# A change to a kernel

A Trainium2 kernel in raw Bass. Each change is traced through the code before it is run; then its result is given, and at the end why.

## The inputs

From the reference program:

~~~python
D_MODEL = 1024
BATCH = 1
SEQ = 256
DEPTH = 1
SSD_EXPAND = 2
D_INNER = SSD_EXPAND * D_MODEL
SSD_HEAD_DIM = 64
SSD_HEADS = D_INNER // SSD_HEAD_DIM
SSD_GROUPS = 8
SSD_STATE = 128
SSD_CONV = 5
SSD_CHUNK = 128
CONV_DIM = D_INNER + 2 * SSD_GROUPS * SSD_STATE
ATTN_HEAD_DIM = 64
ATTN_Q_HEADS = D_MODEL // ATTN_HEAD_DIM
ATTN_KV_HEADS = 4
ATTN_WIDTH = ATTN_Q_HEADS * ATTN_HEAD_DIM
KV_WIDTH = ATTN_KV_HEADS * ATTN_HEAD_DIM
WINDOW = 128
BLOCK = 128
N_BUCKETS = 32
MAX_DISTANCE = 128
D_FF = 4 * D_MODEL
EPS = 1e-6
IN_SPLITS = (D_INNER, CONV_DIM, 2 * SSD_HEADS, ATTN_WIDTH, KV_WIDTH, KV_WIDTH, 2 * D_MODEL)
N_IN = sum(IN_SPLITS)
GRID_W = 64
N_HEADS = 8
HEAD_DIM = 64
ATTN_WIDTH_2 = N_HEADS * HEAD_DIM
CONV_WIDTH = D_MODEL // 2
CONV_K = 3
WIN_ROWS_MAX = 8
WIN_COLS = 16
Q_COL_BLOCK = 16
KEY_COL_SPAN = 32
D_FF_2 = 4 * D_MODEL
NEG_INF = -1e30
PROJ_SPLITS = [ATTN_WIDTH_2, ATTN_WIDTH_2, ATTN_WIDTH_2, CONV_WIDTH, CONV_WIDTH, CONV_WIDTH, D_MODEL]
def setup_inputs(seed=0):
    out = dict(first_inputs(seed))
    for name, value in second_inputs(seed + 1).items():
        if name != "x":
            out[name + "_2"] = value
    return out
def setup_inputs(seed=0):
    import zlib
    import numpy as np
    out = dict(_drawn_inputs(seed))
    spreads = {}
    factors = {'attn_sink': 8.0,
     'norm1_g_2': 4.884,
     'q_norm_g_2': 64.0,
     'k_norm_g_2': 64.0,
     'norm2_g_2': 35.408,
     'rpb_2': 8.0}
    for name, (base, spread) in spreads.items():
        noise = np.random.default_rng([zlib.crc32(name.encode()), seed]).standard_normal(out[name].shape)
        drawn = base * np.exp(spread * noise) if base else spread * noise
        out[name] = __import__('jax').numpy.asarray(drawn.astype(out[name].dtype))
    for name, factor in factors.items():
        out[name] = (out[name] * factor).astype(out[name].dtype)
    return out
~~~

## The kernel

This version passes the check below. Parts that the changes do not touch are left out, as marked.

~~~python
import math
from contextlib import ExitStack
import concourse.bass as bass
from concourse import mybir
F32 = mybir.dt.float32
F32R = mybir.dt.float32r
I32 = mybir.dt.int32
ALU = mybir.AluOpType
ACT = mybir.ActivationFunctionType
AX_X = mybir.AxisListType.X
P = 128
TOK = 256
RT = TOK // P
D = 1024
EPS = 1e-6
NEG = -1e30
D_INNER = 2048
HEADS = 32
GROUPS = 8
PER_GROUP = HEADS // GROUPS
GW = D_INNER // GROUPS
# ... lines 22 to 33 left out
RPB_ROWS, RPB_COLS = 15, 31
GRID_W = 64
# ... lines 36 to 38 left out
AHEAD = 2
# ... lines 40 to 48 left out
S_GATE = 31
S_AO = 39
S_SO = 43
S_WO = 51
S_MI = 55
S_MO = 71
S_Q2 = 87
# ... lines 56 to 66 left out
SLOTS = 147
# ... lines 68 to 72 left out
PARAM_AT = {}
# ... lines 74 to 92 left out
    for name, first, form, count in STRETCHES:
        assert first == len(table)
        before = sum(row[0] == name for row in table)
# ... lines 96 to 104 left out
def build(nc, w_stream, w_dt, x_in, params_in, table_in, onehot_in, gate_bias_in, post_in, rpb_in,
# ... lines 106 to 108 left out
    with ctx:
        base = (nc.sbuf_base + 31) // 32 * 32
        def at(name, shape, offset, dt=F32):
            return nc.alloc_sbuf_tensor_at(name, shape, dt, offset=base + offset)
# ... lines 113 to 120 left out
        def param(name):
            first, width = PARAM_AT[name]
# ... lines 123 to 125 left out
        tri = param("tri").rearrange("p (m k) -> p m k", m=4)
# ... lines 127 to 162 left out
        bc = at("bc", [P, 16, TOK], 116736)
# ... lines 164 to 169 left out
        zg_half = [at(f"zg{i}", [P, RT, D], home) for i, home in enumerate((167776, 175968))]
        def xtok(rows, first, count):
            return xtok_half[first // D][:, rows, first % D:first % D + count]
        def zg(rows, first, count):
            return zg_half[first // D][:, rows, first % D:first % D + count]
        all_rows = slice(0, RT)
# ... lines 176 to 184 left out
        prob_t1 = [at(f"prob_t1_{i}", [P, RT, 4, P], 124928 + 4096 * i) for i in range(2)]
        onehot = at("onehot", [33, REL_W], 133120)
        table = at("table", [33, Q_HEADS], 135168)
        rel_row = at("rel_row", [Q_HEADS, REL_W], 137216)
# ... lines 189 to 197 stand in the diff
        cum_hi = at("cum_hi", [P, 4, P], 178016, F32R)
        cum_lo = at("cum_lo", [P, 4, P], 180064)
        cum_sign = at("cum_sign", [P, 4, P], 182112)
        cum = at("cum", [P, 4, P], 198496)
        cum_l = [at("cum_l0", [P, 2, PER_GROUP, P], 194400, F32R), at("cum_l1", [P, 2, PER_GROUP, P], 202592, F32R)]
        cum_s = [at("cum_s0", [P, 4, P], 206688, F32R), at("cum_s1", [P, 4, P], 155712, F32R)]
        state = at("state", [P, 2, GW], 208736)
        x_state = at("x_state", [P, 2, GW], 210784)
# ... lines 206 to 230 left out
        ps = ctx.enter_context(nc.psum_tensor("ps", [P, 8, 512], F32))
        def sem(name):
            return ctx.enter_context(nc.semaphore(name))
        landed = [sem(f"piece_landed{i}") for i in range(RAW_RING)]
        hi_ready, lo_ready, piece_done = sem("hi_ready"), sem("lo_ready"), sem("piece_done")
        half_landed, half_lo = sem("half_landed"), sem("half_lo")
        quarter_hi = [sem(f"quarter_hi{i}") for i in range(2)]
        warm_ready = sem("warm_ready")
        filled = [sem(f"bank_filled{b}") for b in range(8)]
        drained = [sem(f"bank_drained{b}") for b in range(8)]
        act_chain, dve_chain = sem("act_chain"), sem("dve_chain")
        x_landed = [sem(f"x_landed{r}") for r in range(RT)]
        first_params_landed, params_landed, rel_landed = (
            sem("first_params_landed"), sem("params_landed"), sem("rel_landed"))
        row_one, rel_saved, bias1_landed = sem("row_one"), sem("rel_saved"), sem("bias1_landed")
        pads_zero, a_ready = sem("pads_zero"), sem("a_ready")
        ssq_ready, meansq_ready, root_ready = sem("ssq_ready"), sem("meansq_ready"), sem("root_ready")
        hn_ready, turned_hi, x_ready = sem("hn_ready"), sem("turned_hi"), sem("x_ready")
        tile_hi = sem("tile_hi")
        dt_neg, dt_exp, adt_ready, state_scaled = sem("dt_neg"), sem("dt_exp"), sem("adt_ready"), sem("state_scaled")
        negmax_ready, exp_ready, prob_ready, ot_hi_ready = (
# ... lines 252 to 257 stand in the diff
        adt_wide_ready, cum_hi_ready, tables_ready, cum_s_ready = (
            sem("adt_wide_ready"), sem("cum_hi_ready"), sem("tables_ready"), sem("cum_s_ready"))
        gated, gsq_ready, gmean_ready, groot_ready, y_normed = (
            sem("gated"), sem("gsq_ready"), sem("gmean_ready"), sem("groot_ready"), sem("y_normed"))
        gate_bias_landed, gate_bias_second, gate_bias_rest, gate_ready = (
            sem("gate_bias_landed"), sem("gate_bias_second"), sem("gate_bias_rest"), sem("gate_ready"))
        mixed_ready, post_landed = sem("mixed_ready"), sem("post_landed")
        lows_out, square_ready, ff_hi_ready, ff_ready = (
            sem("lows_out"), sem("square_ready"), sem("ff_hi_ready"), sem("ff_ready"))
        bias2_landed, bias2_masked = sem("bias2_landed"), sem("bias2_masked")
        hsum_ready, hmean_ready, hroot_ready, qk_normed = (
            sem("hsum_ready"), sem("hmean_ready"), sem("hroot_ready"), sem("qk_normed"))
        tap2_ready, conv2_ready, co_hi_ready, co_ready = (
            sem("tap2_ready"), sem("conv2_ready"), sem("co_hi_ready"), sem("co_ready"))
        scale_ready, wide_ready = sem("scale_ready"), sem("wide_ready")
        out_saved = sem("out_saved")
        uses, fills, where = [0] * 8, [0] * 8, {}
        def ready(eng, key):
            eng.wait_ge(*where[key][2])
        def emptied(eng, key):
            eng.wait_ge(drained[where[key][0]], where[key][1] + 1)
        def drain_of(key):
            return drained[where[key][0]], 1
# ... lines 281 to 284 left out
        def _(pe):
# ... lines 286 to 309 left out
            def stream_hi_first(s):
                name, form, chunk, part, opens, closes = slots[s]
                hi, lo = w_hi[s % SPLIT_RING], w_lo[s % SPLIT_RING]
                turned_first, key = hi_first[name]
                if form == "wide":
# ... lines 315 to 334 left out
                    for i in range(4):
# ... lines 336 to 339 left out
                        if closes and i < 3:
                            ins.then_inc(*fill_of((name, chunk, i)))
# ... lines 342 to 397 left out
            def stream_q2(s):
                bank0 = 2 * pair[0]
                first_turned = 20
                for r in range(RT):
                    claim(("q2", 0, r), bank0 + r)
                    tokens = slice(r * P, r * P + P)
# ... lines 404 to 464 left out
            def stream_wide(s):
                name, form, chunk, part, opens, closes = slots[s]
# ... lines 467 to 494 left out
            def stream(s, between=None):
                name, form, chunk, part, opens, closes = slots[s]
# ... lines 497 to 681 left out
            def conv_turn(c):
                pe.wait_ge(conv_silu, c + 1)
# ... lines 684 to 698 left out
            def ssd_diagonal(g):
                claim(("y", g), 4)
                pe.wait_ge(decay_scaled, 2 * (g + 1))
                for c in range(RT):
                    for h in range(PER_GROUP):
                        o = c * GW + h * HD
                        f = g * GW + h * HD
                        ins = pe.matmul(ps[:, 4, o:o + HD], decay[g % 2][c][:, h, :], xtok(c, f, HD),
                                        start=True, stop=True)
                ins.then_inc(*fill_of(("y", g)))
            def ssd_states(g):
                claim(("state", g), 7)
                pe.wait_ge(x_state_ready, 2 * (g + 1))
                for i in range(RT):
                    ins = pe.matmul(ps[:, 7, i * GW:i * GW + GW], btok[:, 1 - i, g * P:g * P + P],
                                    x_state[:, i, :], start=True, stop=True)
                ins.then_inc(*fill_of(("state", g)))
            def ssd_decay(g, c):
                pe.wait_ge(cum_s_ready, g + 1)
                for d in range(2):
                    key = ("decay", g, c, d)
                    claim(key, 5 + d)
                    pe.matmul(ps[:, 5 + d, :], cum_s[g % 2][:, 2 * c + d, :], cum_l[c][:, d, :, :],
# ... lines 722 to 732 stand in the diff
                claim("cum", 6)
                pe.wait_ge(adt_wide_ready, 1)
                for u in range(4):
                    pe.matmul(ps[:, 6, u * P:u * P + P], adt_wide[:, u].rearrange("p q h -> p (q h)"),
                              tri[:, u % 2], start=True, stop=False)
# ... lines 738 to 740 left out
            def ssd_cb(g):
                claim(("cb", g), 7)
                for c in range(RT):
                    ins = pe.matmul(ps[:, 7, c * P:c * P + P], bc[:, g, c * P:c * P + P],
                                    bc[:, 8 + g, c * P:c * P + P], start=True, stop=True)
                ins.then_inc(*fill_of(("cb", g)))
            def ssd_across(g):
                emptied(pe, ("state", g))
                claim(("off", g), 7)
                for i in range(RT):
                    ins = pe.matmul(ps[:, 7, i * GW:i * GW + GW], bc[:, 8 + g, i * P:i * P + P],
                                    state[:, i, :], start=True, stop=True)
                ins.then_inc(*fill_of(("off", g)))
            def slot_middle(s):
                if 0 <= s - 10 < 8:
                    values1(s - 10)
                if 0 <= s - 97 < 4:
                    values2(s - 97)
                if s in TURN_AT:
# ... lines 760 to 766 stand in the diff
                    ssd_diagonal(s - 29)
                    ssd_across(s - 29)
            turn_between = {"mo": lambda: norm2_turn(0), "wo2": lambda: norm_turn(3, row_and_half)}
            pe.wait_ge(warm_ready, 1)
# ... lines 771 to 774 left out
            for s in range(SLOTS):
                name, form, chunk, part, opens, closes = slots[s]
# ... lines 777 to 828 left out
                if 0 <= s - 27 < GROUPS:
                    if s == 27:
                        pe.wait_ge(conv_silu, 8)
# ... lines 832 to 898 left out
        def _(act):
            chain = [0]
            def link(ins):
                chain[0] += 1
                ins.then_inc(act_chain, 1)
                act.wait_ge(act_chain, chain[0])
            def split_hi(s):
# ... lines 906 to 910 left out
                act.activation(split_home(s)[0][:, 0:width(s)], raw[s % RAW_RING][:, 0:width(s)],
                               ACT.Copy).then_inc(hi_ready, 1)
# ... lines 913 to 934 left out
            def mix_hi(j):
                for q in range(4):
                    ready(act, (f"mix{j}", q))
                    act.activation(ht_hi[:, 2 * q:2 * q + 2, :],
                                   ps[:, bank((f"mix{j}", q)), :].rearrange("p (a b) -> p a b", a=2),
                                   ACT.Copy).then_inc(turned_hi, 1)
# ... lines 941 to 955 left out
            def norm2_hi(r):
                for k in range(2):
                    ready(act, ("norm2", r, k))
                    for i in range(4):
                        f = 4 * k + i
                        ins = act.activation(ht_hi[:, f, r * P:r * P + P],
                                             ps[:, bank(("norm2", r, k)), i * P:i * P + P],
                                             ACT.Copy, scale=gain[:, 2, f:f + 1])
                    ins.then_inc(turned_hi, 1)
            def exps(a, logit, first, sink):
                act.wait_ge(negmax_ready, first + a + 1)
                k = a % 2
                for h in range(4):
                    ins = act.activation(logit[k][:, h, :], logit[k][:, h, :], ACT.Exp,
                                         bias=soft[:, k, 1, h:h + 1], accum_out=soft[:, k, 3, h:h + 1])
                if sink:
                    ins = act.activation(soft[:, k, 4, :], soft[:, k, 2, :], ACT.Exp)
                ins.then_inc(exp_ready, 1)
# ... lines 974 to 981 stand in the diff
                               ACT.Exp).then_inc(*drain_of(key))
            def values_hi(a):
                r, tile = a // 4, 2 * (a % 4)
                ready(act, ("a1o", a))
                act.activation(ot_hi[:, tile:tile + 2, r * P:r * P + P],
                               ps[:, 7, 0:2 * P].rearrange("p (h i) -> p h i", h=2),
                               ACT.Copy).then_inc(ot_hi_ready, 1)
            def conv_active(c):
# ... lines 990 to 992 left out
                dest = acc_of(c)[:, :, :] if c < 4 else bc[:, 4 * (c - 4):4 * (c - 4) + 4, :]
                act.activation(dest, acc_of(c)[:, :, :], ACT.Silu).then_inc(conv_silu, 1)
            def prob_out(name, a, half, prob_t):
                key = (name + "p", a, half)
                ready(act, key)
                act.activation(prob_t[a % 2][:, :, 2 * half:2 * half + 2, :],
                               ps[:, 6 + half, :].rearrange("p (j h i) -> p j h i", j=2, h=2),
                               ACT.Copy).then_inc(*drain_of(key))
            def feed_forward(name, c):
                first = 8 * (name == "mi2") + c
                for half in range(2):
                    b = 4 * (c % 2) + 2 * half
                    ready(act, (name, c, 2 * half)), ready(act, (name, c, 2 * half + 1))
                    if c or name == "mi2":
                        act.wait_ge(ff_ready, 2 * first - 1 + half)
                    act.activation(ff_sum[half][:, :, :], ps[:, b:b + 2, TOK:2 * TOK],
                                   ACT.Copy).then_inc(lows_out, 1)
                for half in range(2):
                    act.wait_ge(square_ready, 2 * first + half + 1)
                    act.activation(ff_hi[:, 4 * c + 2 * half:4 * c + 2 * half + 2, :], ff_sum[half][:, :, :],
                                   ACT.Copy).then_inc(ff_hi_ready, 1)
# ... lines 1014 to 1025 left out
            for j in range(4):
                turned_hi_gain("norm0", j, ht_hi, lambda f: gain[:, 0, f:f + 1])
                if j == 0:
                    act.wait_ge(half_landed, 16)
                    act.activation(w_hi[0][:, 512:1024], raw[0][:, 512:1024], ACT.Copy).then_inc(quarter_hi[1], 1)
                    act.wait_ge(landed[0], 16)
                    act.activation(w_hi[0][:, 1024:], raw[0][:, 1024:], ACT.Copy).then_inc(hi_ready, 1)
            split_hi(1)
            for s in range(SLOTS):
                if 0 <= s - 28 < GROUPS:
                    g = s - 28
                    key = ("cb", g)
                    ready(act, key)
                    if g:
# ... lines 1040 to 1052 stand in the diff
                    act.activation(rel_row[:, :], ps[0:Q_HEADS, 4, :], ACT.Copy).then_inc(*drain_of("rel"))
                if s == 1:
                    act.wait_ge(params_landed, 16)
                    act.activation(a_pos[:, :], param("a_log"), ACT.Exp).then_inc(a_ready, 1)
                if name == "q" and closes:
                    for half in range(2):
                        ready(act, ("q", chunk, half))
                        f = 4 * chunk + 2 * half
                        act.activation(q_t[:, f:f + 2, ::-1],
                                       ps[:, bank(("q", chunk, half)), :].rearrange("p (a b) -> p a b", a=2),
                                       ACT.Copy, scale=HD ** -0.5).then_inc(*drain_of(("q", chunk, half)))
                if name == "kv" and closes:
                    for half, dest in enumerate((k_t, v_tok)):
                        ready(act, ("kv", 0, half))
                        act.activation(dest[:, :, :],
                                       ps[:, bank(("kv", 0, half)), :].rearrange("p (a b) -> p a b", a=2),
                                       ACT.Copy).then_inc(*drain_of(("kv", 0, half)))
                if s == S_DT + 1:
                    act.wait_ge(dt_neg, 1)
                    act.activation(dtw[:, 2], dtw[:, 1], ACT.Exp).then_inc(dt_exp, 1)
                if 0 <= s - 10 < 8:
                    values_hi(s - 10)
                if s in TURN_AT:
# ... lines 1076 to 1081 left out
                    act.activation(dest, ps[:, 4, :], ACT.Copy).then_inc(*drain_of(("turn", c, 0)))
                for c in SILU_AT.get(s, ()):
                    conv_active(c)
                if s == 9:
                    ready(act, "sums")
                    act.activation(sums[:, :, :], ps[:, 7, 0:4 * HEADS].rearrange("p (a b) -> p a b", a=4),
                                   ACT.Exp).then_inc(*drain_of("sums"))
                if 0 <= s - 8 < 8:
                    exps(s - 8, logit1, 0, True)
                if name == "xbc" and closes:
# ... lines 1092 to 1099 left out
                    for half in range(2):
                        key = ("xbc", c, half)
                        ready(act, key)
                        act.activation(conv_in[k][:, 2 * half:2 * half + 2, PAD:PAD + TOK],
                                       ps[:, bank(key), :].rearrange("p (a b) -> p a b", a=2),
                                       ACT.Copy).then_inc(*drain_of(key))
# ... lines 1106 to 1114 left out
                if s == 16:
                    conv_active(0), conv_active(1)
                    emptied(act, ("z", 0, 0)), emptied(act, ("z", 0, 1))
                    act.activation(zg(all_rows, 0, 512), zg(all_rows, 0, 512), ACT.Silu).then_inc(z_first_silu, 1)
                if s == 18:
# ... lines 1120 to 1125 stand in the diff
                    for c in range(RT):
                        if g or c:
# ... lines 1128 to 1146 stand in the diff
                    act.wait_ge(gmean_ready, 1)
                    act.activation(gstat[:, 2, :], gstat[:, 1, :], ACT.Sqrt).then_inc(groot_ready, 1)
                if s == S_GATE + 7:
                    for c in range(4):
# ... lines 1151 to 1158 left out
                if s == S_MI - 1:
                    act.preload_act_table(ACT.Sqrt)
# ... lines 1161 to 1180 left out
                if name in ("q2", "k2") and closes:
# ... lines 1182 to 1184 left out
                    for r in range(RT):
# ... lines 1186 to 1192 left out
                        act.activation(ff_tmp[0][:, :], ps[:, bank(key), :],
                                       ACT.Square, scale=scale).then_inc(*drain_of(key))
# ... lines 1195 to 1197 left out
                if name == "v2" and closes:
                    for r in range(RT):
                        ready(act, ("v2", 0, r))
                        act.activation(v2[:, r, :], ps[:, bank(("v2", 0, r)), :],
                                       ACT.Copy, scale=row_scale[:, 0, r:r + 1]).then_inc(*drain_of(("v2", 0, r)))
                if s == 93:
                    for j in range(4):
                        key = ("qk", j)
                        ready(act, key)
                        act.activation(qk2_t[:, 2 * j:2 * j + 2, ::-1 if j < 2 else 1],
                                       ps[:, bank(key), :].rearrange("p (a b) -> p a b", a=2),
                                       ACT.Copy, scale=qk_gain[:, j // 2:j // 2 + 1]).then_inc(*drain_of(key))
                if 0 <= s - 95 < 4:
                    exps(s - 95, logit2, 8, False)
                if 0 <= s - 97 < 4:
# ... lines 1213 to 1215 left out
                    act.activation(o2_hi[:, 2 * g:2 * g + 2, r * P:r * P + P],
                                   ps[:, 7, 0:2 * P].rearrange("p (h i) -> p h i", h=2),
                                   ACT.Copy).then_inc(ot_hi_ready, 1)
# ... lines 1219 to 1226 left out
                if s == S_CH2 + 4:
                    act.wait_ge(conv2_ready, 1)
                    act.activation(co_hi[:, :, :], acc2[:, :, :], ACT.Copy).then_inc(co_hi_ready, 1)
                if name == "g2" and closes:
                    for r in range(RT):
# ... lines 1232 to 1236 left out
                        act.activation(gates2[:, r, chunk * 512:chunk * 512 + 512], ps[:, bank(key), :],
                                       ACT.Sigmoid, scale=row_scale[:, 0, r:r + 1]).then_inc(*drain_of(key))
# ... lines 1239 to 1249 left out
        def _(dve):
            chain = [0]
            def link(ins):
                chain[0] += 1
                ins.then_inc(dve_chain, 1)
                dve.wait_ge(dve_chain, chain[0])
            def split_lo(s):
                dve.wait_ge(hi_ready, s + 1)
                hi, lo = split_home(s)
                dve.tensor_tensor(lo[:, 0:width(s)], raw[s % RAW_RING][:, 0:width(s)], hi[:, 0:width(s)].bitcast(F32),
                                  ALU.subtract).then_inc(lo_ready, 1)
# ... lines 1261 to 1365 left out
            def softmax_sink(a):
                k, r, u = a % 2, a // 4, a % 4
                sink, at0 = param("sink"), P * (1 - r)
# ... lines 1369 to 1386 left out
            def softmax_max(name, a, logit, bias):
# ... lines 1388 to 1390 left out
                for half in range(2):
                    key = (name + "s", a, half)
                    ready(dve, key)
                    dve.scalar_tensor_tensor(logit[k][:, 2 * half:2 * half + 2, :],
                                             ps[:, 4 + half, :].rearrange("p (h j) -> p h j", h=2),
                                             HD ** -0.5, bias(half), ALU.mult,
                                             ALU.add).then_inc(*drain_of(key))
# ... lines 1398 to 1400 left out
            def values_lo(a):
                r, tiles = a // 4, slice(2 * (a % 4), 2 * (a % 4) + 2)
                dve.wait_ge(ot_hi_ready, a + 1)
                dve.tensor_tensor(ot_lo[:, tiles, r * P:r * P + P],
                                  ps[:, 7, 0:2 * P].rearrange("p (h i) -> p h i", h=2),
                                  ot_hi[:, tiles, r * P:r * P + P].bitcast(F32),
                                  ALU.subtract).then_inc(*drain_of(("a1o", a)))
            def softmax_divide(a, logit, first, sink):
                k = a % 2
                dve.wait_ge(exp_ready, first + a + 1)
# ... lines 1411 to 1435 left out
            def minus_log_dt():
# ... lines 1437 to 1451 left out
                dve.scalar_tensor_tensor(ndt[:, :, :], p, -2.0, f, ALU.mult, ALU.add).then_inc(ndt_ready, 1)
# ... lines 1453 to 1471 left out
            def per_head(values, count):
                return values.unsqueeze(2).to_broadcast([P, count, HD])
            def ssd_choose(g, c):
                ready(dve, ("decay", g, c, 0)), ready(dve, ("decay", g, c, 1))
                both = [ps[:, 5 + d, :].rearrange("p (h l) -> p h l", h=PER_GROUP) for d in range(2)]
                dve.copy_predicated(both[0], tri[:, 2].bitcast(I32).unsqueeze(1).to_broadcast([P, PER_GROUP, P]),
                                    both[1]).then_inc(*drain_of(("decay", g, c, 1)))
            def ssd_weigh(g, c):
                emptied(dve, ("decay", g, c, 0))
                if c == 0:
                    emptied(dve, ("cb", g))
                w = decay[g % 2][c]
# ... lines 1484 to 1489 stand in the diff
                for c in range(RT):
                    ins = dve.tensor_tensor(v[:, c], dt[:, c, HEADS:2 * HEADS].rearrange("p (g h) -> p g h", g=GROUPS),
                                            ps[:, 4, c * GROUPS:c * GROUPS + GROUPS].unsqueeze(2)
                                            .to_broadcast([P, GROUPS, PER_GROUP]), ALU.mult)
                ins.then_inc(*drain_of("twins"))
# ... lines 1495 to 1524 stand in the diff
                    key = ("gate", chunk, r)
                    ready(dve, key)
                    v = gates[:, r, chunk * 512:chunk * 512 + 512]
                    dve.tensor_tensor(v, ps[:, bank(key), :], v, ALU.add).then_inc(*drain_of(key))
            def decay_tables():
                dve.wait_ge(cum_hi_ready, 1)
                dve.tensor_tensor(cum_lo[:, :, :], ps[:, 6, :].rearrange("p (u l) -> p u l", u=4),
                                  cum_hi[:, :, :].bitcast(F32), ALU.subtract).then_inc(*drain_of("cum"))
                link(dve.tensor_scalar(cum_sign[:, :, :], cum_hi[:, :, :].bitcast(F32), quad[:, 0:1], None, ALU.mult))
                emptied(dve, "cum")
                link(dve.scalar_tensor_tensor(cum[:, :, :], cum_lo[:, :, :], quad[:, 1:2], cum_sign[:, :, :],
                                              ALU.mult, ALU.add))
                for c in range(RT):
                    for j in range(PER_GROUP):
# ... lines 1539 to 1541 left out
            def feed_forward(name, c):
                first = 8 * (name == "mi2") + c
                for half in range(2):
                    v = ff_sum[half]
                    dve.wait_ge(lows_out, 2 * first + half + 1)
                    for i in range(2):
                        key = (name, c, 2 * half + i)
                        dve.tensor_tensor(v[:, i, :], ps[:, bank(key), 0:TOK], v[:, i, :],
                                          ALU.add).then_inc(*drain_of(key))
# ... lines 1551 to 1553 left out
                for half in range(2):
                    dve.wait_ge(ff_hi_ready, 2 * first + half + 1)
# ... lines 1556 to 1558 left out
            def mix(j, dest, first, second):
                for r in range(RT):
                    for n in range(2):
# ... lines 1562 to 1565 left out
                        own, other = (a, b) if j == 0 else (b, a)
                        dve.tensor_tensor(own, ps[:, 2 * n + r, :], own, ALU.mult).then_inc(*drain_of(key))
                        emptied(dve, key)
                        emptied(dve, (first, n, r))
                        dve.tensor_tensor(a, a, b, ALU.add).then_inc(mixed_ready, 1)
            def gate_first(name, dest, half):
                for r in range(RT):
                    for n in range(2):
                        ready(dve, (name, n, r))
                        v = dest[:, r, half * D + n * 512:half * D + n * 512 + 512]
                        dve.tensor_tensor(v, ps[:, 2 * n + r, :], v, ALU.mult).then_inc(*drain_of((name, n, r)))
# ... lines 1577 to 1579 left out
            for kt in range(2):
                cols = slice(512 * kt, 512 * kt + 512)
# ... lines 1582 to 1585 left out
            for j in range(4):
                turned_lo_gain("norm0", j, ht_hi, ht_lo, lambda f: gain[:, 0, f:f + 1])
                if j == 0:
                    dve.wait_ge(hi_ready, 1)
                    dve.tensor_tensor(w_lo[0][:, 1024:], raw[0][:, 1024:], w_hi[0][:, 1024:].bitcast(F32),
# ... lines 1591 to 1598 stand in the diff
                    c = TURN_AT[s]
                    ready(dve, ("turn", c, 1))
                    dest = xtok(1, c * 512, 512) if c < 4 else \
                        btok[:, 1, (c - 4) * 512:(c - 4) * 512 + 512]
                    dve.tensor_copy(dest, ps[:, 5, :]).then_inc(*drain_of(("turn", c, 1)))
                late = s in (S_WO - 1, S_MI - 1, S_WO2 - 1, S_MI2 - 1)
                if s == S_SO - 1:
                    dve.wait_ge(gate_ready, 1)
# ... lines 1607 to 1613 stand in the diff
                name, form, chunk, part, opens, closes = slots[s]
                if s == 0:
                    dve.wait_ge(params_landed, 16)
                if s == S_DT:
                    ready(dve, "dt")
                    dve.tensor_copy(dt_feat[0:64, :], ps[0:64, bank("dt"), 0:TOK]).then_inc(*drain_of("dt"))
                if s == S_DT + 1:
                    ready(dve, "dt_turn")
                    for r in range(RT):
                        ins = dve.tensor_tensor(dtw[:, 0, r], ps[:, 6, r * 64:r * 64 + 64],
                                                param("dt_bias"), ALU.add)
                    ins.then_inc(*drain_of("dt_turn"))
# ... lines 1626 to 1648 left out
                if s == 16:
                    dve.tensor_copy(adt_wide[:, :, :, :], adt[:, :, :].rearrange("p c (d h) -> p (c d) h", d=2)
                                    .unsqueeze(2).to_broadcast([P, 4, 4, HEADS]))
                    dve.memset(ndt_wide[:, :, 0:2, :], 0.0)
                    dve.tensor_copy(ndt_wide[:, :, 2:4, :], ndt[:, :, :].rearrange("p c (d h) -> p (c d) h", d=2)
# ... lines 1654 to 1674 stand in the diff
                    if chunk == 2:
                        dve.wait_ge(gate_bias_rest, 32)
                    gate_bias(chunk)
                if s == 37:
                    dve.wait_ge(gsq_ready, 16)
                    mean(GW, gstat[:, 1, :], gstat[:, 0, :]).then_inc(gmean_ready, 1)
                    dve.wait_ge(groot_ready, 1)
                    link(dve.reciprocal(gstat[:, 1, :], gstat[:, 2, :]))
                    for g in range(GROUPS):
                        for c in range(RT):
                            v = xtok(c, g * GW, GW)
# ... lines 1686 to 1715 left out
                if s == S_Q2 + 2:
                    ready(dve, "scale")
                    dve.tensor_copy(scale_row[:, 0, :], ps[:, 4, 0:TOK]).then_inc(*drain_of("scale"))
                    emptied(dve, "scale")
                    link(dve.tensor_tensor(scale_row[:, 1, :], scale_row[:, 0, :], scale_row[:, 0, :], ALU.mult))
                if name in ("cb2", "cc2") and closes:
                    dest, power = (cb2, 0) if name == "cb2" else (cc2, 1)
                    for half in range(2):
                        key = (name, 0, half)
                        ready(dve, key)
                        dve.tensor_tensor(dest[:, 2 * half:2 * half + 2, :],
                                          ps[:, bank(key), :].rearrange("p (a b) -> p a b", a=2),
                                          scale_row[:, power, :].unsqueeze(1).to_broadcast([P, 2, TOK]),
                                          ALU.mult).then_inc(*drain_of(key))
                if name in ("q2", "k2") and closes:
                    part_of = 0 if name == "q2" else 1
                    for r in range(RT):
                        emptied(dve, (name, 0, r))
                        o = (2 * part_of + r) * HEADS2
                        dve.tensor_reduce(hstat[:, 0, o:o + HEADS2],
                                          ff_tmp[0][:, :].rearrange("p (h d) -> p h d", h=HEADS2), AX_X,
                                          ALU.add).then_inc(hsum_ready, 1)
# ... lines 1738 to 1748 left out
                if 0 <= s - 97 < 4:
# ... lines 1750 to 1752 left out
                    dve.tensor_tensor(o2_lo[:, 2 * g:2 * g + 2, r * P:r * P + P],
                                      ps[:, 7, 0:2 * P].rearrange("p (h i) -> p h i", h=2),
                                      o2_hi[:, 2 * g:2 * g + 2, r * P:r * P + P].bitcast(F32),
                                      ALU.subtract).then_inc(*drain_of(("a2o", a)))
# ... lines 1757 to 1809 left out
        def _(pool):
            chain = [0]
            def link(ins):
                chain[0] += 1
                ins.then_inc(pool_chain, 1)
                pool.wait_ge(pool_chain, chain[0])
# ... lines 1816 to 1869 left out
            for row in range(4):
                for row2 in range(4):
                    at0 = (row2 - row + 7) * RPB_COLS + 15 - (GRID_W - 1)
# ... lines 1873 to 1889 left out
def packed(inputs):
# ... lines 1891 to 1921 left out
    at = np.arange(P)
    k, l = at[:, None], at[None, :]
    col = GRID_W - 1 - at % GRID_W
    first = np.clip(col - 8, 0, GRID_W - 16)[:, None]
# ... lines 1926 to 1971 left out
~~~

## The check

Each version is built for the chip and then run in the instruction-level simulator with its race detector on. The run must end, and the outputs must be finite and agree with the reference within bounds. A version can fail by a data race, a semaphore race, a deadlock, NaN or inf, wrong values, a read of memory that it has not written, or a refusal by the build. The simulator fills memory that was never written with NaN and refuses most reads of bytes that still belong to an earlier tile.

## Change 1, to the kernel above

~~~diff
--- before.py
+++ after.py
@@ -189,9 +189,10 @@
         gates = at("gates", [P, RT, 2 * D], 192352)
         decay = [[at(f"decay{i}_{c}", [P, PER_GROUP, P], 142400 + 4096 * i + 2048 * c) for c in range(RT)]
                  for i in range(2)]
-        twins = at("twins", [P, GROUPS, TOK], 146496)
+        twins = [at(f"twins{i}", [P, GROUPS // 2, P], home) for i, home in enumerate((150592, 152640, 178016, 182112))]
         cb = at("cb", [P, RT, P], 154688)
         ndt = at("ndt", [P, RT, 2 * HEADS], 158272)
+        skipped = at("skipped", [P, RT, GW], 150592)
         own_skip = at("own_skip", [P, RT, HEADS], 158784)
         adt_wide = at("adt_wide", [P, 4, 4, HEADS], 175968)
         ndt_wide = at("ndt_wide", [P, 4, 4, HEADS], 184160)
@@ -252,6 +253,7 @@
             sem("negmax_ready"), sem("exp_ready"), sem("prob_ready"), sem("ot_hi_ready"))
         conv_tap0, conv_tapped, conv_silu, z_first_silu = (
             sem("conv_tap0"), sem("conv_tapped"), sem("conv_silu"), sem("z_first_silu"))
+        z_last_silu = sem("z_last_silu")
         ndt_ready = sem("ndt_ready")
         decay_scaled, twins_ready, x_state_ready = sem("decay_scaled"), sem("twins_ready"), sem("x_state_ready")
         pool_chain = sem("pool_chain")
@@ -722,11 +724,11 @@
                               start=True, stop=True).then_inc(*fill_of(key))
             def twin_sums():
                 claim("twins", 4)
-                pe.wait_ge(twins_ready, 1)
+                pe.wait_ge(twins_ready, 4)
                 for c in range(RT):
                     for g in range(GROUPS):
                         at0 = c * GROUPS + g
-                        ins = pe.matmul(ps[:, 4, at0:at0 + 1], twins[:, g, c * P:c * P + P], tri[:, 0, P - 1:P],
+                        ins = pe.matmul(ps[:, 4, at0:at0 + 1], twins[2 * c + g // 4][:, g % 4, :], tri[:, 0, P - 1:P],
                                         start=True, stop=True)
                 ins.then_inc(*fill_of("twins"))
             def cumulate():
@@ -760,7 +762,7 @@
                     conv_turn(TURN_AT[s])
                 if 0 <= s - 28 < GROUPS:
                     ssd_decay(s - 28, 1)
-                    if s == 28:
+                    if s == 29:
                         twin_sums()
                 if 0 <= s - 29 < GROUPS:
                     ssd_states(s - 29)
@@ -974,8 +976,6 @@
             def decay_exps(g, c):
                 key = ("decay", g, c, 0)
                 emptied(act, ("decay", g, c, 1))
-                if g == 1 and c == 0:
-                    ready(act, "twins")
                 if g >= 2:
                     ready(act, ("y", g - 2))
                 act.activation(decay[g % 2][c][:, :, :], ps[:, 5, :].rearrange("p (h l) -> p h l", h=PER_GROUP),
@@ -1040,13 +1040,12 @@
                         act.wait_ge(decay_scaled, 2 * g)
                     act.activation(cb[:, :, :], ps[:, 7, 0:2 * P].rearrange("p (c l) -> p c l", c=2),
                                    ACT.Copy).then_inc(*drain_of(key))
+                    decay_exps(g, 0)
                 late = s in (S_MI - 1, S_MI2 - 1)
                 if s + AHEAD < SLOTS and s != S_Q2 - 1 and not late:
                     split_hi(s + AHEAD)
                 if s == S_Q2 - 2:
                     split_hi(S_Q2 + 1)
-                if 0 <= s - 28 < GROUPS:
-                    decay_exps(s - 28, 0)
                 name, form, chunk, part, opens, closes = slots[s]
                 if s == 0:
                     ready(act, "rel")
@@ -1120,6 +1119,18 @@
                     ready(act, "cum")
                     act.activation(cum_hi[:, :, :], ps[:, 6, :].rearrange("p (u l) -> p u l", u=4),
                                    ACT.Copy).then_inc(cum_hi_ready, 1)
+                if 0 <= s - 29 < GROUPS:
+                    key = ("state", s - 29)
+                    ready(act, key)
+                    act.activation(state[:, :, :], ps[:, 7, :].rearrange("p (a b) -> p a b", a=2),
+                                   ACT.Copy).then_inc(*drain_of(key))
+                if 0 <= s - 28 < GROUPS:
+                    decay_exps(s - 28, 1)
+                if s == 31:
+                    for c in (2, 3):
+                        emptied(act, ("z", c, 0)), emptied(act, ("z", c, 1))
+                    act.activation(zg_half[1][:, :, :], zg_half[1][:, :, :], ACT.Silu).then_inc(z_last_silu, 1)
+                    act.preload_act_table(ACT.Exp)
                 if 0 <= s - 30 < GROUPS:
                     g = s - 30
                     act.wait_ge(gated, g + 1)
@@ -1128,19 +1139,16 @@
                             act.wait_ge(gsq_ready, 2 * g + c)
                         act.activation(junk[:, :], xtok(c, g * GW, GW), ACT.Square,
                                        accum_out=gstat[:, 0, 2 * g + c:2 * g + c + 1]).then_inc(gsq_ready, 1)
-                if 0 <= s - 29 < GROUPS:
-                    key = ("state", s - 29)
-                    ready(act, key)
-                    act.activation(state[:, :, :], ps[:, 7, :].rearrange("p (a b) -> p a b", a=2),
-                                   ACT.Copy).then_inc(*drain_of(key))
-                if 0 <= s - 28 < GROUPS:
-                    decay_exps(s - 28, 1)
+                if s == 27:
+                    act.preload_act_table(ACT.Exp)
                 if name == "z" and closes:
+                    if chunk == 3:
+                        ready(act, "twins")
                     for r in range(RT):
                         key = ("z", chunk, r)
                         ready(act, key)
                         act.activation(zg(r, chunk * 512, 512), ps[:, bank(key), :],
-                                       ACT.Silu if chunk else ACT.Copy).then_inc(*drain_of(key))
+                                       ACT.Silu if chunk == 1 else ACT.Copy).then_inc(*drain_of(key))
                 if s == 26:
                     conv_active(7)
                 if s == 37:
@@ -1484,6 +1492,37 @@
                 dve.tensor_tensor(w[:, :, :], w[:, :, :],
                                   cb[:, c, :].unsqueeze(1).to_broadcast([P, PER_GROUP, P]),
                                   ALU.mult).then_inc(decay_scaled, 1)
+            def make_twins():
+                dve.wait_ge(conv_silu, 8)
+                for c in range(RT):
+                    for half in range(2):
+                        first, tokens = 4 * half, slice(c * P, c * P + P)
+                        dve.tensor_tensor(twins[2 * c + half][:, :, :], bc[:, first:first + 4, tokens],
+                                          bc[:, GROUPS + first:GROUPS + first + 4, tokens],
+                                          ALU.mult).then_inc(twins_ready, 1)
+            def scan_slot(s):
+                g, last = s - 28, s - 29
+                if g < GROUPS:
+                    ssd_choose(g, 0)
+                    ssd_weigh(g, 0)
+                if last > 0:
+                    ssd_skip(last)
+                if g < GROUPS:
+                    ssd_choose(g, 1)
+                if last == 0:
+                    own_terms()
+                    ssd_skip(0)
+                if g == 0:
+                    make_twins()
+                else:
+                    split_lo(s + 1)
+                if g < GROUPS:
+                    ssd_weigh(g, 1)
+                if s == S_GATE + 5:
+                    dve.wait_ge(gate_bias_second, 32)
+                    gate_bias(1)
+                if last >= 0:
+                    ssd_gate(last)
             def own_terms():
                 ready(dve, "twins")
                 v = own_skip[:, :, :].rearrange("p c (g h) -> p c g h", g=GROUPS)
@@ -1495,30 +1534,31 @@
                 emptied(dve, "twins")
                 link(dve.tensor_tensor(own_skip[:, :, :], own_skip[:, :, :],
                                        param("d_skip").unsqueeze(1).to_broadcast([P, RT, HEADS]), ALU.add))
+            def ssd_skip(g):
+                for c in range(RT):
+                    ins = dve.tensor_tensor(skipped[:, c, :].rearrange("p (h d) -> p h d", h=PER_GROUP),
+                                            xtok(c, g * GW, GW).rearrange("p (h d) -> p h d", h=PER_GROUP), per_head(own_skip[:, c, 4 * g:4 * g + 4], 4), ALU.mult)
+                link(ins)
             def ssd_gate(g):
                 own = xtok(all_rows, g * GW, GW)
                 ready(dve, ("y", g))
-                dve.wait_ge(x_state_ready, 2 * (g + 1))
-                for c in range(RT):
-                    v = xtok(c, g * GW, GW).rearrange("p (h d) -> p h d", h=PER_GROUP)
-                    ins = dve.tensor_tensor(v, v, per_head(own_skip[:, c, 4 * g:4 * g + 4], 4), ALU.mult)
-                link(ins)
-                if g + 1 < GROUPS:
-                    ssd_weigh(g + 1, 1)
                 ready(dve, ("off", g))
                 for i in range(RT):
                     ins = dve.tensor_tensor(y_off[:, i].rearrange("p (h d) -> p h d", h=PER_GROUP),
                                             ps[:, 7, i * GW:i * GW + GW].rearrange("p (h d) -> p h d", h=PER_GROUP),
                                             per_head(sums[:, i, 4 * g:4 * g + 4], 4), ALU.mult)
                 ins.then_inc(*drain_of(("off", g)))
-                dve.tensor_tensor(own, ps[:, 4, :].rearrange("p (c f) -> p c f", c=2), own, ALU.add).then_inc(*drain_of(("y", g)))
+                dve.wait_ge(x_state_ready, 2 * (g + 1))
+                dve.tensor_tensor(own, ps[:, 4, :].rearrange("p (c f) -> p c f", c=2), skipped[:, :, :], ALU.add).then_inc(*drain_of(("y", g)))
                 emptied(dve, ("off", g))
                 emptied(dve, ("y", g))
                 link(dve.tensor_tensor(own, own, y_off[:, :, :], ALU.add))
                 if g == 0:
                     dve.wait_ge(z_first_silu, 1)
-                elif g % 2 == 0:
-                    emptied(dve, ("z", g // 2, 0)), emptied(dve, ("z", g // 2, 1))
+                elif g == 2:
+                    emptied(dve, ("z", 1, 0)), emptied(dve, ("z", 1, 1))
+                elif g == 4:
+                    dve.wait_ge(z_last_silu, 1)
                 dve.tensor_tensor(own, own, zg(all_rows, g * GW, GW), ALU.mult).then_inc(gated, 1)
             def gate_bias(chunk):
                 for r in range(RT):
@@ -1591,8 +1631,8 @@
                                       ALU.subtract).then_inc(lo_ready, 1)
             split_lo(1)
             for s in range(SLOTS):
-                if 0 <= s - 28 < GROUPS:
-                    ssd_choose(s - 28, 0)
+                if 28 <= s <= 36:
+                    scan_slot(s)
                 if 0 <= s - 10 < 8:
                     values_lo(s - 10)
                 if s in TURN_AT:
@@ -1607,7 +1647,9 @@
                     gate_first("ao", gates, 1)
                 if s == LAST_TAPS:
                     conv_taps(7, (2, 3))
-                if s + AHEAD < SLOTS and s != S_Q2 - 1 and not late:
+                if 37 <= s <= 39:
+                    split_lo(s + 1)
+                if s + AHEAD < SLOTS and s != S_Q2 - 1 and not late and not 28 <= s < 39:
                     split_lo(s + AHEAD)
                 if s == S_Q2 - 2:
                     split_lo(S_Q2 + 1)
@@ -1654,21 +1696,6 @@
                                     .unsqueeze(2).to_broadcast([P, 4, 2, HEADS])).then_inc(adt_wide_ready, 1)
                 if s == 18:
                     decay_tables()
-                if s == 27:
-                    dve.wait_ge(conv_silu, 8)
-                    dve.tensor_tensor(twins[:, :, :], bc[:, 0:GROUPS, :], bc[:, GROUPS:2 * GROUPS, :],
-                                      ALU.mult).then_inc(twins_ready, 1)
-                if 0 <= s - 28 < GROUPS:
-                    ssd_weigh(s - 28, 0)
-                    ssd_choose(s - 28, 1)
-                if s == 28:
-                    ssd_weigh(0, 1)
-                    own_terms()
-                if s == S_GATE + 5:
-                    dve.wait_ge(gate_bias_second, 32)
-                    gate_bias(1)
-                if 0 <= s - 29 < GROUPS:
-                    ssd_gate(s - 29)
                 if name == "gate" and closes and chunk != 1:
                     if chunk == 0:
                         dve.wait_ge(gate_bias_landed, 32)
~~~

### Trace

1. Hunks in order.
 - Layout: `twins` becomes four `[P, 4, P]` tiles at 150592, 152640, 178016 and 182112. `skipped` is added at 150592.
 - Semaphore `z_last_silu` is added.
 - PE: `twin_sums` waits for 4, indexes four tiles, and moves from slot 28 to 29 (bank 4).
 - ACT: the `twins` wait leaves `decay_exps`. `decay_exps(g, 0)` moves ahead of `split_hi`. The state copy and `decay_exps(g, 1)` move ahead of the squares. There is one Silu over `zg_half[1]` at slot 31, table preloads, and a `twins` wait before z chunk 3. z chunks 2 and 3 become Copy.
 - DVE: `make_twins`, `scan_slot` and `ssd_skip` are added. `ssd_gate` reads `skipped`. `split_lo` runs one slot ahead over slots 28 to 39. The old slot-27 and scan blocks go.

2. Bytes of the new tiles. Each twin is 4*128*4 = 2048 bytes: 150592–152640, 152640–154688, 178016–180064, 182112–184160. `decay[1][1]` ends at 146496+4096 = 150592 and `cb` starts at 154688, so the first two fit between. `zg1` is 175968–184160, 4096 per row. Twins 2 and 3 are therefore columns 512..1023 of rows 0 and 1, which is z chunk 3 exactly, and they are also the bytes of `cum_hi` and `cum_sign`. `skipped` (2*256*4 = 2048) is exactly twin 0. `y_off` and `junk` are declared in left-out lines; the old tile covered 146496–154688 only until `twin_sums`, so a clash of theirs with the first two cannot be tested here.

3. Are `cum_hi` and `cum_sign` still read at slot 28? The printed readers are in `decay_tables` at DVE slot 18, and the `link` on `cum_sign` and then on `cum` waits for them. The lasting table is `cum` at 198496, outside this area. Lines 1539 to 1541 are left out. The DVE write comes ten slots later, and no printed reader remains.

4. Can z chunk 3 overwrite the twins before PE reads them? ACT has `if chunk == 3: ready(act, "twins")` ahead of the copies, and `twin_sums` increments on its last matmul. The Trainium skill says matmuls complete in program order, so that count covers all 16. Could this wait lock? The gate takes slots 31 to 38 for four chunks, two slots each; the same width for z puts chunk 3's close at slot 30, consistent with the slot-31 Silu. PE's `twin_sums` is in slot 29 and needs `twins_ready` 4, which DVE supplies in iteration 28. No cycle.

5. `make_twins` indices: half 0 reads B groups 0..3 and C groups 8..11, half 1 reads 4..7 and 12..15. Tile `2 * c + half` is read as `twins[2 * c + g // 4][:, g % 4, :]`; for c=1, g=6 that is tile 3, row 2, correct. Four increments meet the wait for 4. `conv_silu` 8 comes from `conv_active(7)` at ACT slot 26.

6. Is `decay[1]` safe without its old wait? The old tile overlapped it; the new ones stop short. Its earlier occupants are not printed, but `decay_exps(1, 0)` follows `choose(1, 0)`, which follows PE's `decay(1, 0)` and DVE's own wait for `conv_silu` 8. The wait had one reason visible, and that reason is gone.

7. `split_lo` numbering: iteration 27 does 29; 28 does none; 29 does 30; 30 does 31; 36 does 37; 37, 38 and 39 do 38, 39 and 40; then 39 passes `not 28 <= s < 39` and does 41. Each piece occurs once, in order, so `lo_ready` counts stay true. PE slot 30 needs piece 30 from DVE iteration 29, and nothing before that split in the iteration waits on slot 30.

8. First trips for a lock.
 - Iteration 28: DVE `choose(0,0)` uses PE's fill from slot 27's end (the line is left out; the slot-28 `ssd_decay(…, 1)` fits it). ACT copies `cb`, runs exps(0,0), then `split_hi(30)`. DVE weighs; PE's decay(0,1) follows; DVE chooses (0,1), makes twins, and weighs after ACT's exps(0,1).
 - Iteration 29: ACT's `cb` copy waits `decay_scaled` 2, met at the end of DVE 28. DVE chooses and weighs (1,0), chooses (1,1), then `own_terms` waits for `twin_sums`, which PE issues right after decay(1,1). The drain of bank 4 releases `ssd_diagonal(0)`.
 - ACT's state copy waits for `ssd_states(0)`: bank 7 was drained by ACT's `cb` copy, and `x_state_ready` comes from Pool. Then exps(1,1) releases DVE `weigh(1,1)`. `ssd_gate(0)` drains bank 7 for the cb of group 2.
 
 ACT's state wait ahead of exps(1,1) does not depend on `weigh(1,1)`, so the moved order closes.

9. Middle trip, 33: g=5, last=4. `ssd_skip(4)` runs before `choose(5,1)`. ACT's exps(5,0) needs `y(3)`, issued by PE in slot 32. `ssd_gate(4)` waits `z_last_silu` 1, which ACT posts in slot 31. Last trip, 36: g=8 does no choosing; `ssd_skip(7)`, `split_lo(37)`, `gate_bias(1)` on a fill from slot 34, `ssd_gate(7)`. The squares then reach `gsq_ready` 16 at slot 37.

10. Could `ssd_skip` and `ssd_gate` race? `skipped` for g=0 is written after `ready(dve, "twins")`, hence after PE read twin 0. `link(ins)` follows both halves; the Trainium skill says DVE's drain does not make a same-engine read-after-write safe, and this wait is a semaphore. For later g, the previous reader incremented the y drain, on which `emptied(dve, ("y", g))` waits. The in-place write of `xtok` now comes only in the bank-4 add, after both `ready y` (PE's read) and `x_state_ready` 2(g+1) (Pool's read). The removed wait is thus moved, not lost. Values agree: y plus skip*x, then plus y_off.

11. z and tables. Chunk 1 still gets Silu on evacuation, chunk 0 at slot 16, chunks 2 and 3 by the slot-31 pass, which waits for all four drains first. Groups 4..7 read half 1 and wait at g=4; groups 2 and 3 read chunk 1 after its drains. No element is activated twice or missed. The preloads alter only the active table.

12. PSUM and operands. ACT reads bank 5 only after `choose` completes, and bank 7 users alternate through claims and drains as before. `ssd_skip` takes SBUF operands starting at partition 0. The add takes one PSUM tensor, within the skill's limit of one for VectorE. Growth in SBUF is nil.

13. The riskiest new access is twins 2 and 3 inside z chunk 3, closed by `ready(act, "twins")`; next is `skipped` over twin 0, closed by the wait in `own_terms`. The unseen addresses of `y_off` and `junk` remain as the residue. The forecast is a pass.

Verdict before the run: it passes the check (chance of passing: 84 in 100).

### Result

The version passed the check. It also gave the right result on a Trainium2 chip.

## Why change 1 passed

A near version failed with a data race:

~~~text
RaceCondition: Single-core race (core 0)
WRITE(xtok0_87) without proper synchronization with prior op READ(xtok0_87) which is PE instruction #1486, but this WRITE is only synchronized with PE instructions through #1483.
Prior Instruction I-1865 :  PE Matmult wait:S[decay_scaled]>=2 out=[dt.float32@ps_set+2048:[[4096, 128], [1, 64]]] in=[dt.float32@xtok0_87_set:[[2048, 128], [1, 64]], dt.float32@decay0_0_107_set:[[512, 128], [1, 128]]] start_tensor_calc=True stop_tensor_calc=True tile_size=(128, 128) tile_position=(0, 0) 
[cut]
~~~

From that version to this one:

~~~diff
--- before.py
+++ after.py
@@ -193,4 +193,5 @@
         cb = at("cb", [P, RT, P], 154688)
         ndt = at("ndt", [P, RT, 2 * HEADS], 158272)
+        skipped = at("skipped", [P, RT, GW], 150592)
         own_skip = at("own_skip", [P, RT, HEADS], 158784)
         adt_wide = at("adt_wide", [P, 4, 4, HEADS], 175968)
@@ -1535,8 +1536,7 @@
                                        param("d_skip").unsqueeze(1).to_broadcast([P, RT, HEADS]), ALU.add))
             def ssd_skip(g):
-                dve.wait_ge(x_state_ready, 2 * (g + 1))
                 for c in range(RT):
-                    v = xtok(c, g * GW, GW).rearrange("p (h d) -> p h d", h=PER_GROUP)
-                    ins = dve.tensor_tensor(v, v, per_head(own_skip[:, c, 4 * g:4 * g + 4], 4), ALU.mult)
+                    ins = dve.tensor_tensor(skipped[:, c, :].rearrange("p (h d) -> p h d", h=PER_GROUP),
+                                            xtok(c, g * GW, GW).rearrange("p (h d) -> p h d", h=PER_GROUP), per_head(own_skip[:, c, 4 * g:4 * g + 4], 4), ALU.mult)
                 link(ins)
             def ssd_gate(g):
@@ -1549,5 +1549,6 @@
                                             per_head(sums[:, i, 4 * g:4 * g + 4], 4), ALU.mult)
                 ins.then_inc(*drain_of(("off", g)))
-                dve.tensor_tensor(own, ps[:, 4, :].rearrange("p (c f) -> p c f", c=2), own, ALU.add).then_inc(*drain_of(("y", g)))
+                dve.wait_ge(x_state_ready, 2 * (g + 1))
+                dve.tensor_tensor(own, ps[:, 4, :].rearrange("p (c f) -> p c f", c=2), skipped[:, :, :], ALU.add).then_inc(*drain_of(("y", g)))
                 emptied(dve, ("off", g))
                 emptied(dve, ("y", g))
~~~

The place most easily broken is the skip product, which `scan_slot` now runs ahead of `ssd_gate`. The PE's `ssd_diagonal(g)` reads `xtok(c, f, HD)`. In the kernel before the change the in-place product stood after `ready(dve, ("y", g))`, the fill that the last diagonal matmul increments.

The near version wrote `v` in place inside `ssd_skip`, whose only wait ahead of that write is for `x_state_ready`. No printed line makes that wait cover the diagonal matmuls.

The message names this read: an output at `ps_set+2048`, which is bank 4 (4 × 512), with inputs `xtok0_87` and `decay0_0_107` and `wait:S[decay_scaled]>=2`. That is the first matmul of `ssd_diagonal(0)`, PE #1486. The write was ordered only through #1483. That is likely the last `twin_sums` matmul, seen through `ready(dve, "twins")` in `own_terms`, with the two `ssd_states(0)` matmuls between.

Here `ssd_skip` only reads `xtok` and writes `skipped`. The first write to `xtok` in the scan is the bank-4 add, behind `ready(dve, ("y", g))` and the moved `x_state_ready` wait. The deciding rule, that an overwrite must be ordered after every earlier reader, is what the message enforces. The Trainium skill likewise says engines are ordered only by semaphores. The near version on the chip: not run.

The trace in hindsight. Step 10 decided it: it names both readers of `xtok` on other engines, PE and Pool, and the two waits for them ahead of the overwrite.

One false phrase stands in step 10: "now comes only in the bank-4 add". `own` is also written by the `y_off` add and by the `zg` multiply. Both follow that add behind `emptied(dve, ("y", g))`, so the conclusion holds.

Step 13 ranked the twins inside z chunk 3 first and `skipped` over twin 0 next, and did not list the `xtok` overwrite, which is what broke in the near version.

Step 4's slot 30 for z chunk 3 was inferred, and step 8's first decay fill rested on left-out lines. The pass under the race detector settles step 2's doubt over `y_off` and `junk` for this build, and step 3's over lines 1539 to 1541.

To carry over. When an in-place update is moved earlier on one engine's queue, list every other engine that still reads the old bytes and check that a wait for each reader comes before the first write; a wait for one reader need not cover another.
